# A change to a kernel

A Trainium2 kernel in Tile. Each change is traced through the code before it is run; then its result is given, and at the end why.

## The inputs

From the reference program:

~~~python
D_MODEL = 1024
BATCH = 1
SEQ = 1024
DEPTH = 1
DEC_BATCH = 8
DEC_SEQ = 4
PAST_LEN = 4096
PAGE_SIZE = 128
N_HEADS = 8
KV_HEADS = 2
GROUP = N_HEADS // KV_HEADS
HEAD_DIM = 64
Q_W = N_HEADS * HEAD_DIM
KV_W = KV_HEADS * HEAD_DIM
WINDOW = 128
REL_BUCKETS = 32
REL_MAX_DIST = 128
D_RNN = D_MODEL
RNN_BLOCKS = 16
RNN_BS = D_RNN // RNN_BLOCKS
CONV_W = 4
RG_C = 8.0
D_FF = 4 * D_MODEL
PLE_DIM = 256
EPS = 1e-6
NEG_INF = -1e30
IN_SIZES = (Q_W, KV_W, KV_W, D_RNN, D_RNN, D_MODEL, D_MODEL)
IN_COLS = sum(IN_SIZES)
IN_SPLITS = [int(s) for s in np.cumsum(IN_SIZES)[:-1]]
kernel_name = "hybrid_swa_sink_rglru_decode_step"
~~~

The reference program's inputs, by name, type and shape:

~~~text
x_prompt: float32 [1, 1024, 1024]
x_sample: float32 [8, 4, 1024]
cache_k_win: float32 [1, 8, 128, 2, 64]
cache_v_win: float32 [1, 8, 128, 2, 64]
state_conv: float32 [1, 8, 3, 1024]
state_h: float32 [1, 8, 1024]
p_prompt: float32 [1, 1, 1024, 256]
p_sample: float32 [1, 8, 4, 256]
rel_bias: float32 [32, 8]
norm1_g: float32 [1, 1024]
w_in: float32 [1, 1024, 4864]
q_norm_g: float32 [1, 64]
k_norm_g: float32 [1, 64]
sinks: float32 [1, 8]
w_o_attn: float32 [1, 512, 1024]
conv_w: float32 [1, 4, 1024]
conv_b: float32 [1, 1024]
rg_wa: float32 [1, 16, 64, 64]
rg_ba: float32 [1, 1024]
rg_wx: float32 [1, 16, 64, 64]
rg_bx: float32 [1, 1024]
rg_lambda: float32 [1, 1024]
w_o_rnn: float32 [1, 1024, 1024]
w_out: float32 [1, 1024, 1024]
norm2_g: float32 [1, 1024]
w_up: float32 [1, 1024, 4096]
w_down: float32 [1, 4096, 1024]
ple_norm_g: float32 [1, 1024]
w_ple_gate: float32 [1, 1024, 1024]
w_ple: float32 [1, 256, 1024]
~~~

## The kernel

This version passes the check below. Parts that the changes do not touch are left out, as marked.

~~~python
import heapq
import math
from collections import deque
from contextlib import ExitStack
from itertools import chain
import numpy as np
import concourse.bass as bass
import concourse.tile as tile
from concourse import mybir
from concourse._compat import with_exitstack
F32 = mybir.dt.float32
F32R = mybir.dt.float32r
AF = mybir.ActivationFunctionType
ALU = mybir.AluOpType
P = 128
D = 1024
KT = D // P
NP = 1024
NB, NT = 8, 4
NS = NB * NT
T = NP + NS
CW = T // 3
CH = [(c * CW, CW) for c in range(3)]
TH, CQ = T // 2, T // 4
H, G, HD, WIN = 8, 2, 64, 128
QW, KVW = 512, 128
FF = 4096
# ... lines 28 to 49 left out
class Flow:
    def __init__(self):
        self.now, self.count, self.queue = 0, 0, []
    def later(self, chunks, fn):
        heapq.heappush(self.queue, (self.now + chunks, self.count, fn))
        self.count += 1
    def run(self, steps, chunks=0):
        def resume():
            wait = next(steps, None)
            if wait is not None:
                self.later(wait, resume)
        self.later(chunks, resume)
# ... lines 62 to 69 left out
def trunk(ctx: ExitStack, tc: tile.TileContext, I, O):
    nc = tc.nc
    PE, ACT, DVE, POOL, SP = nc.tensor, nc.scalar, nc.vector, nc.gpsimd, nc.sync
# ... lines 73 to 75 left out
    flow = Flow()
# ... lines 77 to 88 left out
        def tile(shape, dtype, tag, name):
            return homes[tag[0]].tile(shape, dtype, tag=tag, name=name)
# ... lines 91 to 102 left out
    def fetch():
        if coming:
            load, split = coming.popleft()
            raws.append((load(), split))
    def divide():
        if raws:
            raw, split = raws.popleft()
            ready.append(split(raw))
# ... lines 111 to 114 left out
    def split_w(raw, nk, low=DVE, high=ACT.copy):
# ... lines 116 to 118 left out
        low.tensor_tensor(lo[:, :nk, :], raw[:, :nk, :], f32(hi[:, :nk, :]), op=ALU.subtract)
# ... lines 120 to 122 left out
    def use_w(w, c0, nk=KT, r0=0, low=DVE, high=ACT.copy):
        def load():
            raw = raw_tile()
            SP.dma_start(raw[:, :nk, :], w[r0:r0 + nk * P, c0:c0 + P].rearrange("(k p) c -> p k c", p=P))
            return raw
        coming.append((load, lambda raw: split_w(raw, nk, low, high)))
    def use_w_q(w, j):
        def load():
            raw = raw_tile()
            for g in range(G):
                c0 = (4 * g + j) * HD
                SP.dma_start(raw[:, :, g * HD:(g + 1) * HD], w[:, c0:c0 + HD].rearrange("(k p) c -> p k c", p=P))
            return raw
        coming.append((load, lambda raw: split_w(raw, KT)))
    def use_w_att(w, c0):
        def load():
            raw = raw_tile()
            for g in range(G):
                SP.dma_start(raw[g * HD:(g + 1) * HD, :4, :],
                             w[g * 256:(g + 1) * 256, c0:c0 + P].rearrange("(k p) c -> p k c", p=HD))
            return raw
        coming.append((load, lambda raw: split_w(raw, 4)))
    def use_w_rg(j):
        def load():
            raw = raw_tile()
            wr = raw[:, 0:2, :]
            cols = wr.rearrange("p b (h c) -> p (b h) c", h=2)
            for o in (slice(0, HD), slice(HD, P)):
                for name, at in (("rg_wa", slice(0, 4, 3)), ("rg_wx", slice(1, 3))):
                    SP.dma_start(cols[o, at], I[name][0, 2 * j:2 * j + 2].rearrange("b i o -> i b o"))
            return wr
        def split(wr):
            rg = big.tile([P, 4, P], F32R, tag="d5", name="rg")
            ACT.copy(rg[:, 0:2, :], wr)
            POOL.tensor_tensor(rg[:, 2:4, :], wr, f32(rg[:, 0:2, :]), op=ALU.subtract)
            return rg[:, 0:2, :], rg[:, 2:4, :]
        coming.append((load, split))
# ... lines 160 to 164 left out
        use_w_q(w_in, j)
    for j in range(KT):
        use_w(w_in, OFF_GRL + j * P)
    for j in range(KT):
        use_w(w_in, OFF_XR + j * P)
        use_w(w_in, OFF_GR + j * P, high=POOL.tensor_copy)
        use_w_rg(j)
        use_w(w_in, OFF_GA + GA_ORDER[KT - 1 - j] * P)
    for j in GA_ORDER:
        use_w_att(I["w_o_attn"][0], j * P)
    def product(ps, wk, xk, nk):
        for k in range(nk):
            wh, wl = wk(k)
            xh, xl = xk(k)
            PE.matmul(ps, wh, xh, start=k == 0, stop=False)
            PE.matmul(ps, wh, xl, start=False, stop=False)
            PE.matmul(ps, wl, xh, start=False, stop=k == nk - 1)
    def piece(w, xk, nk, c, epilogue, banks=main_bank):
        wh, wl = w
        t0, n = CH[c]
        ps = banks()[:, :n]
        product(ps, lambda k: (wh[:, k, :], wl[:, k, :]),
                lambda k: tuple(a[:, t0:t0 + n] for a in xk(k)), nk)
        epilogue(c, t0, n, ps)
    def linear(xk, nk, epilogue):
        w = weights()
# ... lines 191 to 204 stand in the diff
    POOL.memset(f32(blk), 0.0)
    for g in range(G):
        POOL.memset(f32(blk[g * HD:(g + 1) * HD, g * HD:(g + 1) * HD]), 1.0)
    xa = big.tile([P, KT, T], F32R, tag="a", name="xa")
    xb = big.tile([P, KT, T], F32R, tag="b", name="xb")
    g1 = big.tile([P, T], F32, tag="e5", name="g1")
    xp, xs = I["x_prompt"][0], I["x_sample"].rearrange("b t d -> (b t) d")
    tiles = [(t * P, P) for t in range(8)] + [(NP, NS)]
    def rows(prompt, sample, t0, n):
        return prompt[t0:t0 + n] if t0 < NP else sample
    cx = [big.tile([P, 4, T], F32, tag=f"c{i}", name=f"cx{i}") for i in range(2)]
    xin = [cx[1][:, t, :D] for t in range(4)]
    xin += [big.tile([P, T], F32, tag=f"e{t}", name="xt")[:, :D] for t in range(3)]
    xin += [cx[0][:, t, :D] for t in range(2)]
    squares = cx[0][:, 3, :D]
    xns = list(xin)
    xns[2] = cx[0][:, 2, :D]
    def load_x(t):
        t0, n = tiles[t]
        SP.dma_start(xin[t][:n], rows(xp, xs, t0, n))
    sums, root, tmp = (const1.tile([P, 9], F32, name=n) for n in ("sums", "root", "tmp"))
    POOL.memset(sums, 1.0)
    by_pool = (2, 3, 4, 6, 7)
    def squared(t):
        n = tiles[t][1]
        xt = xin[t][:n]
        ACT.activation(squares[:n], xt, AF.Square, accum_out=sums[:n, t:t + 1])
        if t in by_pool:
            POOL.tensor_tensor(xns[t][:n], xt, g1[:n, :D], op=ALU.mult)
    def roots(a, b):
        ms, r, u = (v[:, a:b] for v in (sums, root, tmp))
        DVE.tensor_scalar(ms, ms, 1.0 / D, EPS, op0=ALU.mult, op1=ALU.add)
        rsqrt(r, ms, u)
# ... lines 238 to 245 left out
    def turned(t):
        t0, n = tiles[t]
        xn = xns[t]
        for h in range(2):
            ps = main_bank() if t == 1 else bank()
            pv = ps.rearrange("p (k t) -> p k t", k=4)[:, :, :n]
            for k in range(4):
                kk = 4 * h + k
                PE.transpose(pv[:, k, :], xn[:n, kk * P:(kk + 1) * P], ident[:n, :n])
            ACT.copy(xa[:, 4 * h:4 * h + 4, t0:t0 + n], pv)
            DVE.tensor_tensor(xb[:, 4 * h:4 * h + 4, t0:t0 + n], pv, f32(xa[:, 4 * h:4 * h + 4, t0:t0 + n]), op=ALU.subtract)
    def xnk(k):
        return xa[:, k, :], xb[:, k, :]
    def col(name, j, n=1):
        return vec[:, vec_at[name] + j:vec_at[name] + j + n]
# ... lines 261 to 264 left out
    vec_at = {"g2": 0, "g3": 8, "cw": 16, "cb": 48, "ba": 56, "bx": 64, "lam": 72}
    def load_vectors():
# ... lines 267 to 269 left out
        for key, name in (("g2", "norm2_g"), ("g3", "ple_norm_g"), ("cw", "conv_w"), ("cb", "conv_b"),
# ... lines 271 to 274 left out
        yield 4
        ps = bank()
        PE.transpose(ps[:, :80], vrow[:80, :], ident[:80, :80])
        DVE.tensor_copy(vec, ps[:, :80])
    qh = big.tile([P, 4, T], F32R, tag="c0", name="qh")
    ql = big.tile([P, 4, T], F32R, tag="c1", name="ql")
    kh = [big.tile([P, T], F32R, tag=f"d{g}", name=f"kh{g}") for g in range(G)]
    kl = [big.tile([P, T], F32R, tag=f"d{2 + g}", name=f"kl{g}") for g in range(G)]
# ... lines 283 to 285 left out
    def project_normalised(tag, gain, dest):
        raw = big.tile([P, T], F32, tag=tag, name="raw")
        def epilogue(c, t0, n, ps):
# ... lines 289 to 293 left out
            sq, ms, r = (f[:, k, :n] for k in range(3))
            ACT.copy(x, ps)
            ACT.activation(hi, x, AF.Square)
            POOL.tensor_tensor(sq, x, x, op=ALU.mult)
            POOL.tensor_tensor(lo, sq, f32(hi), op=ALU.subtract)
            def rest():
# ... lines 300 to 302 left out
                DVE.tensor_scalar(ms, b, 1.0 / HD, EPS, op0=ALU.mult, op1=ALU.add)
                ACT.activation(r, ms, AF.Ln)
                ACT.activation(r, r, AF.Exp, scale=-0.5)
                yield 1
                newton(r, ms, sq)
                DVE.scalar_tensor_tensor(x, x, gain, r, op0=ALU.mult, op1=ALU.mult)
                yield 1
                dest(c, t0, n, x)
            flow.run(rest(), 3 if 3 <= i < 10 else 2)
# ... lines 312 to 316 left out
    def put_k(c, t0, n, kn):
        for g in range(G):
            o, other = halves(g)
            hi, lo = kh[g][:, t0:t0 + n], kl[g][:, t0:t0 + n]
            ACT.copy(hi[o], kn[o])
            ACT.copy(hi[other], kn[o])
            DVE.tensor_tensor(lo[o], kn[o], f32(hi[o]), op=ALU.subtract)
            POOL.tensor_tensor(lo[other], kn[o], f32(hi[o]), op=ALU.subtract)
        if c == 2:
            DVE.tensor_copy(knew, kn[:, n - NS:])
            flow.later(2, lambda: window_out(kn[:, n - NS - WIN:n - NS], knew, "k"))
    def window_out(last, new, which):
        ps = bank()
# ... lines 330 to 340 left out
    s_dram = spill.tile([KT, P, T], F32, name="s_dram")
    def gate_r(j):
        st = stream.tile([P, T], F32, tag="st", name="sgr")
        linear(xnk, KT,
               lambda c, t0, n, ps: ACT.copy(st[:, t0:t0 + n], ps))
        SP.dma_start(s_dram[j], st)
    def put_q(j):
        def put(c, t0, n, qn):
            for g, low in enumerate((DVE, POOL)):
                o, other = halves(g)
                both = (qh, ql)[g][:, j, t0:t0 + n]
                ACT.copy(both[o], qn[o])
                low.tensor_tensor(both[other], qn[o], f32(both[o]), op=ALU.subtract)
            if c == 2:
                DVE.tensor_copy(qnew[:, j, :], qn[:, n - NS:])
        return put
# ... lines 357 to 367 left out
        ps = main_bank()
# ... lines 369 to 373 left out
    def biases():
        for g in range(G):
# ... lines 376 to 378 left out
            bias.append(b)
# ... lines 380 to 386 left out
        yield 2
        nonlocal sb
        sb = const1.tile([P, G, NK], F32, tag="sb", name="sb")
        ps = bank()[:, :G * (WIN + NT + 1)].rearrange("p (g k) -> p g k", g=G)
        PE.matmul(ps, each, few, start=True, stop=True)
# ... lines 392 to 397 left out
    vt = stream.tile([P, T], F32, tag="st", name="vt")
# ... lines 399 to 415 left out
    put_v = lambda c, t0, n, ps: ACT.copy(vt[:, t0:t0 + n], ps)
    held = []
    hold = lambda *a: held.append(a)
    def release(put):
        put(*held.pop(0))
# ... lines 421 to 440 left out
    flow.step()
# ... lines 442 to 453 left out
    flow.step()
# ... lines 455 to 460 left out
    flow.step()
# ... lines 462 to 465 left out
    flow.step()
    piece(w_k, xnk, KT, 2, put_kraw)
    divide()
    flow.step()
    piece(w_v, xnk, KT, 2, put_v)
    flow.step()
    vs = [big.tile([P, 8, P], F32R, tag=f"d{4 + g}", name="vs") for g in range(G)]
    def turn_v():
        for h in range(2):
# ... lines 475 to 478 left out
            for g in range(G):
                o, other = halves(g)
                v = vs[g][:, 4 * h:4 * h + 4, :]
                ACT.copy(v[:, :, o], pv[:, :, o])
                DVE.tensor_tensor(v[:, :, other], pv[:, :, o], f32(v[:, :, o]), op=ALU.subtract)
            yield 1
        window_out(vt[:, NP - WIN:NP], vt[:, NP:], "v")
    flow.run(turn_v(), 1)
    flow.run(load_vectors(), 0)
    flow.run(biases(), 11)
    for j, tag in enumerate(("e7", "e2", "e3", "e6")):
        linear(xnk, KT, project_normalised(tag, qg, put_q(j)))
    def attend():
# ... lines 492 to 519 left out
        def turn(g, b, S):
            ph = big.tile([P, 2, 512], F32R, tag=f"e{4 + 2 * g}", name="ph")
            pl = big.tile([P, 2, 512], F32R, tag=f"e{5 + 2 * g}", name="pl")
            for kb in range(2 if b else 1):
# ... lines 524 to 526 left out
                ACT.copy(ph[:, kb, :], ps)
                DVE.tensor_tensor(pl[:, kb, :], ps, f32(ph[:, kb, :]), op=ALU.subtract)
            return ph, pl
        def values(g, b, parts):
# ... lines 531 to 533 left out
            for kb, kt in enumerate(kts):
                for part in parts:
                    PE.matmul(ps, vs[g][:, kt, :], part[:, kb, :], start=kb == 0 and part is parts[0],
                              stop=kt == b and part is parts[1])
            ACT.copy(sums[o], ps[other])
            DVE.tensor_tensor(sums[o], sums[o], ps[o], op=ALU.add)
        def keep(b):
            q = slice(b * WIN, (b + 1) * WIN)
            v = sums.rearrange("p (j q) -> p j q", j=4)
            ACT.copy(qh[:, :, q], v)
            DVE.tensor_tensor(ql[:, :, q], v, f32(qh[:, :, q]), op=ALU.subtract)
        sums = big.tile([P, 4 * WIN], F32, tag="d7", name="sums")
        S = [None] * G
        for g in range(G):
            S[g] = logits(g, 0)
            yield 1
        for b in range(8):
            parts = [None] * G
            for g in range(G):
# ... lines 553 to 557 left out
                yield 1
            for g in range(G):
                values(g, b, parts[g])
            if b < 7:
                yield 1
        keep(7)
    def attend_samples():
# ... lines 565 to 568 left out
        e4 = big.tile([P, T], F32, tag="e4", name="e4")
# ... lines 570 to 574 left out
        for g in range(G):
# ... lines 576 to 584 left out
            qz.append(z)
        yield 2
        kt = big.tile([P, NB, P], F32, tag="e5", name="kt")
        for h in range(2):
# ... lines 589 to 591 left out
            ACT.copy(kt[:, 4 * h:4 * h + 4, :], ps.rearrange("p (s w) -> p s w", s=4))
        yield 1
        m, nm, den, es = (const1.tile([P, G], F32, tag="s" + n, name=n) for n in ("mx", "nm", "den", "es"))
        for g in range(G):
# ... lines 596 to 608 left out
            yield 1 + g
        ps = bank()
# ... lines 611 to 615 left out
        yield 1
        ps = bank()
        PE.matmul(ps[:, :2 * P], vnew, ptn[:NS], start=True, stop=True)
        pv = ps[:, 2 * P:].rearrange("p (g k) -> p g k", g=G)
        for s in range(NB):
            if s == NB // 2:
                yield 1
            PE.matmul(pv[:, :, s * 16:(s + 1) * 16], cv[:, s, :], pt[:, :, s * 16:(s + 1) * 16], start=True, stop=True)
        yield 1
# ... lines 625 to 629 left out
        for g in range(G):
# ... lines 631 to 635 left out
            for j in range(4):
                ACT.copy(hv[:, :, :, j], av[:, :, :, j])
                DVE.tensor_tensor(lv[:, :, :, j], av[:, :, :, j], f32(hv[:, :, :, j]), op=ALU.subtract)
    lam = col("lam", 0, KT)
# ... lines 640 to 642 left out
    def decay():
        DVE.tensor_scalar(la, lam, -1.0, None, op0=ALU.mult)
        DVE.tensor_tensor(ls, la, lam, op=ALU.max)
        ACT.activation(ls, ls, AF.Sigmoid, scale=-1.0)
        POOL.tensor_scalar(lz, ls, -1.0, 2.0, op0=ALU.mult, op1=ALU.add)
        yield 1
        DVE.reciprocal(lz, lz)
        POOL.tensor_tensor(lz, lz, ls, op=ALU.mult)
        POOL.tensor_tensor(lz2, lz, lz, op=ALU.mult)
        POOL.tensor_scalar(lp, lz2, 1.0 / 17, 1.0 / 15, op0=ALU.mult, op1=ALU.add)
        for d in (13, 11, 9, 7, 5, 3, 1):
            POOL.tensor_tensor(lp, lp, lz2, op=ALU.mult)
            POOL.tensor_scalar(lp, lp, 1.0 / d, None, op0=ALU.add)
            if d in (11, 5):
                yield 1
        POOL.tensor_tensor(lp, lp, lz, op=ALU.mult)
        DVE.tensor_scalar(la, la, 0.0, 8.0, op0=ALU.max, op1=ALU.mult)
        POOL.tensor_scalar(lp, lp, 16.0, None, op0=ALU.mult)
        POOL.tensor_tensor(pc8, lp, la, op=ALU.add)
        POOL.tensor_scalar(nc8, pc8, -1.0, None, op0=ALU.mult)
        POOL.tensor_scalar(nc16, pc8, -2.0, None, op0=ALU.mult)
    flow.run(decay(), 24)
    srow = stream.tile([P, T], F32, tag="st", name="srow")
# ... lines 666 to 669 left out
        ps = bank()
# ... lines 671 to 673 left out
    flow.later(2, turn_state)
    flow.run(chain(attend(), attend_samples()), 2)
    for j in range(KT):
        gate_r(j)
    rnn, open_gates = [], {}
    a_dram = spill.tile([KT, P, T], F32, name="a_dram")
    def recur(j):
        xr = big.tile([P, T], F32, tag="d6", name="xr")
        xsp = const1.tile([P, NB, 7], F32, tag="xsp", name="xsp", bufs=2)
        POOL.memset(xr[:, 0:3], 0.0)
        def put_xr(c, t0, n, ps):
            if c < 2:
                ACT.copy(xr[:, 3 + t0:3 + t0 + n], ps)
            else:
                ACT.copy(xr[:, 3 + t0:3 + NP], ps[:, :n - NS])
                ACT.copy(xsp[:, :, 3:], ps[:, n - NS:].rearrange("p (s t) -> p s t", t=NT))
        POOL.tensor_copy(xsp[:, :, 0:3], state[:, j, :24].rearrange("p (s w) -> p s w", w=3))
        linear(xnk, KT, put_xr)
        xc = big.tile([P, T], F32, tag="d0", name="xc")
        xcs = xc[:, NP:].rearrange("p (s t) -> p s t", t=NT)
        cw = lambda i: col("cw", i * KT + j)
        ACT.activation(xc[:, :NP], xr[:, 3:3 + NP], AF.Identity, scale=cw(3), bias=col("cb", j))
        ACT.activation(xcs, xsp[:, :, 3:7], AF.Identity, scale=cw(3), bias=col("cb", j))
# ... lines 697 to 701 left out
        gl = big.tile([P, T], F32, tag=f"e{j}", name="gl")
        def gates():
            divide()
            rg = ready.popleft()
            xhl = [big.tile([P, T], F32R, tag=f"d{1 + 2 * b}", name="xhl") for b in range(2)]
            for b, low in enumerate((POOL, DVE)):
                o, other = halves(b)
                ACT.copy(xhl[b][o], xc[o])
                low.tensor_tensor(xhl[b][other], xc[o], f32(xhl[b][o]), op=ALU.subtract)
            yield 3
            wh, wl = rg
            rt = big.tile([P, T], F32, tag="d2", name="rt")
            it = big.tile([P, T], F32, tag="d4", name="it")
            for c, (t0, n) in enumerate(CH):
                t = slice(t0, t0 + n)
                for b in range(2):
# ... lines 718 to 721 left out
                    ACT.activation(rt[o, t], ps[o], AF.Sigmoid, bias=col("ba", j)[o])
                    ACT.activation(it[o, t], ps[other], AF.Sigmoid, bias=col("bx", j)[o])
                if c == 1:
                    yield 1
            a = big.tile([P, T], F32, tag="d7", name="a")
            a2 = big.tile([P, T], F32, tag="d1", name="a2")
            ACT.activation(a2, rt, AF.Exp, scale=nc16[:, j:j + 1])
            ACT.activation(a, rt, AF.Exp, scale=nc8[:, j:j + 1])
            ACT.activation(rt, rt, AF.Tanh, scale=pc8[:, j:j + 1])
            POOL.tensor_tensor(it, it, xc, op=ALU.mult)
            yield 1
            DVE.scalar_tensor_tensor(rt, a2, 1.0, rt, op0=ALU.add, op1=ALU.mult)
            yield 1
            ACT.activation(rt, rt, AF.Sqrt)
            DVE.tensor_tensor(rt, rt, it, op=ALU.mult)
            a0 = a[:, NP:].rearrange("p (s t) -> p s t", t=NT)[:, :, 0]
            b0 = rt[:, NP:].rearrange("p (s t) -> p s t", t=NT)[:, :, 0]
            ah = const1.tile([P, NB], F32, tag="ah", name="ah")
            DVE.tensor_tensor(ah, a0, state[:, j, 24:32], op=ALU.mult)
            DVE.tensor_tensor(b0, b0, ah, op=ALU.add)
            DVE.memset(a0, 0.0)
            DVE.tensor_tensor_scan(a, a, rt, 0.0, op0=ALU.mult, op1=ALU.add)
            yield 1
            POOL.tensor_copy(state[:, j, 35:36], a[:, NP - 1:NP])
            POOL.tensor_copy(state[:, j, 24:32], a[:, NP:].rearrange("p (s t) -> p s t", t=NT)[:, :, NT - 1])
            POOL.tensor_tensor(gl, a, gl, op=ALU.mult)
            rnn.append(gl)
        flow.run(gates(), 1)
        linear(xnk, KT,
               lambda c, t0, n, ps: ACT.activation(gl[:, t0:t0 + n], ps, AF.Gelu_apprx_tanh))
        st = stream.tile([P, T], F32, tag="st", name="sga")
        if j < KT - 2:
            linear(xnk, KT,
                   lambda c, t0, n, ps: ACT.copy(st[:, t0:t0 + n], ps))
            SP.dma_start(a_dram[GA_ORDER[KT - 1 - j]], st)
        else:
            linear(xnk, KT,
                   lambda c, t0, n, ps: ACT.activation(st[:, t0:t0 + n], ps, AF.Sigmoid))
# ... lines 760 to 784 stand in the diff
    left = ctx.enter_context(tc.tile_pool(name="left", bufs=1, side="left", reuse_waits="tile"))
    A = [None] * KT
    def load_gate_a(j):
        A[j] = big.tile([P, T], F32, tag=f"d{j}", name="A")
        if j not in open_gates:
            SP.dma_start(A[j], a_dram[j])
    def open_gate_a(j):
        if j not in open_gates:
            ACT.activation(A[j], A[j], AF.Sigmoid)
            open_gates[j] = A[j]
    def last_rows():
        crow = stream.tile([P, T], F32, tag="st", name="crow")
        for h in range(2):
            ps = bank()
            for j in range(4):
                PE.transpose(ps[:36, j * P:(j + 1) * P], state[:, 4 * h + j, :], ident)
            DVE.tensor_copy(crow[:36, h * 512:(h + 1) * 512], ps[:36, :])
        SP.dma_start(O["conv_prompt"][0, 0], crow[32:35, :D])
        SP.dma_start(O["conv_sample"][0].rearrange("s w d -> (s w) d"), crow[0:24, :D])
        SP.dma_start(O["h_prompt"][0], crow[35:36, :D])
        SP.dma_start(O["h_sample"][0], crow[24:32, :D])
    pp, psm = I["p_prompt"][0, 0], I["p_sample"][0].rearrange("b t d -> (b t) d")
    ph, pl = (left.tile([P, 2, T], F32R, tag=f"ring{i}", name="pe") for i in range(2))
    wple = [left.tile([P, 2, D], F32R, tag=f"ring{2 + i}", name="wple") for i in range(2)]
    HALF = [slice(0, TH), slice(TH, T)]
    phases = [("rnn", 0), ("out", 0)] + [(kind, f) for f in range(FF // D) for kind in ("up", "down")]
    FIRST_UP = 2
    place, blocks = {}, {}
    def block_source(ph_, name):
        kind, f = phases[ph_]
        mh_, kh_ = int(name[1]) - 1, int(name[2]) - 1
        w, r0, c0 = {"rnn": (I["w_o_rnn"][0], 0, 0), "out": (I["w_out"][0], 0, 0),
                     "up": (I["w_up"][0], 0, f * D), "down": (I["w_down"][0], f * D, 0)}[kind]
        src = w[r0 + kh_ * 512:r0 + kh_ * 512 + 512, c0 + mh_ * 512:c0 + mh_ * 512 + 512]
        return src.rearrange("(k p) c -> p k c", p=P)
    def load_block(ph_, name):
        i = {"A12": 0, "A11": 1, "A21": 2, "A22": 3}[name]
        if ph_:
            i = place[ph_ - 1, {"A12": "A21", "A11": "A22", "A21": "A11", "A22": "A12"}[name]]
        t = left.tile([P, 4, 512], F32, tag=f"w{i}", name="wblock")
        place[ph_, name], blocks[ph_, name] = i, t
        src = block_source(ph_, name)
        for h in range(2):
            SP.dma_start(t[:, 2 * h:2 * h + 2, :], src[:, 2 * h:2 * h + 2, :])
    def embedding():
# ... lines 830 to 835 left out
        load_block(0, "A12")
        yield 4
        def split(ks, o, ps):
            ACT.copy(ph[:, ks, o], ps)
            DVE.tensor_tensor(pl[:, ks, o], ps, f32(ph[:, ks, o]), op=ALU.subtract)
        ps = bank()
        for k in range(2):
            PE.transpose(ps[:, k * NS:(k + 1) * NS], prow[:, k * P:(k + 1) * P], ident[:NS, :NS])
        split(slice(0, 2), slice(NP, T), ps[:, :2 * NS].rearrange("p (k t) -> p k t", k=2))
        load_block(0, "A11")
        yield 1
        for h in range(2):
            for k in range(2):
# ... lines 849 to 852 left out
                yield 1
        load_block(0, "A21")
        for k in range(2):
            ACT.copy(wple[0][:, k, :], wraw[:, k])
            DVE.tensor_tensor(wple[1][:, k, :], wraw[:, k], f32(wple[0][:, k, :]), op=ALU.subtract)
            yield 1
        load_block(0, "A22")
    e_dram = spill.tile([KT, P, T], F32, name="e_dram")
    def embed(j):
        e = stream.tile([P, T], F32, tag="st", name="e")
        for c in range(4):
            o = slice(c * CQ, (c + 1) * CQ)
            ps = main_bank()[:, :CQ]
            product(ps, lambda k: tuple(w[:, k, j * P:(j + 1) * P] for w in wple), lambda k: (ph[:, k, o], pl[:, k, o]), 2)
            ACT.copy(e[:, o], ps)
            flow.step()
        SP.dma_start(e_dram[j], e)
    def attention_tile(i):
        j = GA_ORDER[i]
        if i + 2 < KT:
            load_gate_a(GA_ORDER[i + 2])
        linear(lambda k: (qh[:, k, :], ql[:, k, :]), 4,
               lambda c, t0, n, ps: DVE.tensor_tensor(A[j][:, t0:t0 + n], open_gates[j][:, t0:t0 + n], ps, op=ALU.mult))
        if i + 1 < KT:
            open_gate_a(GA_ORDER[i + 1])
    load_gate_a(GA_ORDER[0])
    load_gate_a(GA_ORDER[1])
    flow.run(embedding(), 2)
    for i in range(6):
        attention_tile(i)
    last_rows()
    for j in range(KT):
        embed(j)
    ring = [left.tile([P, 2, 2, TH], F32R, tag=f"ring{i}", name=f"ring{i}") for i in range(4)]
    s2 = [stream.tile([P, 4, 2 * P], F32, tag="st", name="s2") for _ in range(2)]
    xc_dram = spill.tile([28, P, 2, TH], F32, name="xc_dram")
    X, xn, shared = [None] * KT, [[None, None] for _ in range(4)], {}
    PRODUCTS = [("A12", "B21"), ("A11", "B11"), ("S2", "T2"), ("S3", "T3"), ("A22", "T4"), ("S1", "T1"), ("S4", "B22")]
    W_HOME = {"A12": "A12", "A11": "A11", "S3": "A21", "A22": "A22", "S1": "A11"}
    B_HOME = {"B21": (1, 0), "B11": (0, 0), "T2": (0, 0), "T3": (0, 1), "T4": (1, 0), "T1": (0, 0), "B22": (1, 1)}
    NPH = len(phases)
    STEPS = 28 * NPH
    def kept_place(j2, th_):
        return f"d{(2, 3, 0, 1)[j2] if th_ == 0 else (5, 7, 4, 6)[j2]}"
    def w_view(ph_, name, p2):
        if name in ("S2", "S4"):
            return s2[p2]
        return blocks[ph_, W_HOME.get(name, name)][:, :, 2 * p2 * P:2 * (p2 + 1) * P]
    def b_view(ph_, k2, kh_, th_):
        kind, f = phases[ph_]
        if kind == "rnn":
# ... lines 904 to 912 stand in the diff
        if at == 0:
            for c in cols:
                ACT.activation(b("A12")[:, :, c], b("A12")[:, :, c], AF.Identity, scale=-1.0)
        elif at == 3:
            for c in cols:
                ACT.activation(b("A11")[:, :, c], b("A11")[:, :, c], AF.Identity, scale=-1.0)
        elif at == 4:
            for c in cols:
                POOL.dma_start(b("A21")[:, :, c], b("A11")[:, :, c], accum_op=ALU.add)
        elif at == 5:
            for p2, c in enumerate(cols):
                SP.dma_start(s2[p2], block_source(ph_, "A22")[:, :, c])
        elif at == 8:
            for p2, c in enumerate(cols):
                POOL.dma_start(s2[p2], b("A21")[:, :, c], accum_op=ALU.add)
        elif at == 13:
            for c in cols:
                SP.dma_start(b("A11")[:, :, c], block_source(ph_, "A21")[:, :, c])
        elif at == 15:
            for c in cols:
                POOL.dma_start(b("A11")[:, :, c], b("A22")[:, :, c], accum_op=ALU.add)
        elif at == 17:
            for p2, c in enumerate(cols):
# ... lines 936 to 953 stand in the diff
        units[u] = [wpool.tile([P, 4, 2 * P], F32R, tag=tag, name=n) for n in ("wuh", "wul")]
        ACT.copy(units[u][0], w_view(ph_, PRODUCTS[q][0], p2))
    def w_low(u):
        ph_, q, p2 = u // 28, u % 28 // 4, u % 4 // 2
        hi, lo = units[u]
        DVE.tensor_tensor(lo, w_view(ph_, PRODUCTS[q][0], p2), f32(hi), op=ALU.subtract)
    def of_product(g):
        return g // 7, g % 7
    def b_sums(g, k2):
        ph_, q = of_product(g)
# ... lines 964 to 976 stand in the diff
        kind, f = phases[ph_]
        r = ring[2 * (g % 2) + k2]
        u = 4 * q + 2 * k2
        if kind == "up" and f:
            for k in range(2):
                SP.dma_start(f32(r[:, k]), xc_dram[u + k])
            return
        src = b_view(ph_, k2, *B_HOME[PRODUCTS[q][1]])
        for i, x in enumerate(src):
            hi, lo = (r[:, :, n, :] if len(src) == 1 else r[:, i, n, :] for n in range(2))
            ACT.copy(hi, x)
            DVE.tensor_tensor(lo, x, f32(hi), op=ALU.subtract)
        if kind == "up":
            for k in range(2):
                SP.dma_start(xc_dram[u + k], f32(r[:, k]))
    x2 = {}
    def x2_parts(j, th_):
        m, p2 = j // 4, j % 4 // 2
        if (m, p2, th_) not in x2:
            row, half = {(0, 0): (p2, 1), (1, 0): (2 + p2, 0), (1, 1): (p2, 0), (0, 1): (2 + p2, 1)}[m, th_]
            x2[m, p2, th_] = (hidden_rows(row, half, F32R, "x2h"),
# ... lines 998 to 1014 stand in the diff
        hi, lo = x2_parts(j, th_)
        DVE.scalar_tensor_tensor(lo, X[j][:, HALF[th_]], col("g3", j), f32(hi), op0=ALU.mult, op1=ALU.subtract)
    def third_gain(j, th_):
        third_high(j, th_)
        third_low(j, th_)
    def evacuate(u, ps):
        ph_, q, p = u // 28, u % 28 // 4, u % 4
        kind, f = phases[ph_]
        def quarter(m, th_):
            r = p + 4 * m
            t = hid[r // 2][th_][:, r % 2] if kind in ("up", "rnn") else X[r][:, HALF[th_]]
# ... lines 1026 to 1057 stand in the diff
                shared[p] = big.tile([P, TH], F32, tag=f"d{4 + p}", name="shared")
                ACT.activation(shared[p].rearrange("p (c n) -> p c n", c=2), ps, AF.Identity, scale=-1.0)
            sh = shared[p].rearrange("p (c n) -> p c n", c=2) if q else None
            for to, op in ([(q11, 0)], [(q11, 0)], [(sh, 1)], [(sh, 0)], [(q21, 1)], [(q22, 1), (q12, 1)], [(q12, 0)])[q]:
                put(to, to, (ALU.subtract, ALU.add)[op])
# ... lines 1063 to 1069 stand in the diff
                       [(q22, ALU.subtract), (q12, ALU.add)], [(q21, ALU.add)],
                       [(q22, ALU.add)] + ([] if last else [(q21, ALU.subtract)]), [(q12, ALU.subtract)])[q]:
            put(to, to, op)
        if last:
            if q == 1:
                flow.later(8, lambda: third_gain(p, 0))
            elif q == 4:
                DVE.tensor_tensor(q21, q21, q22, op=ALU.add)
                flow.later(5, lambda: third_gain(p + 4, 0))
# ... lines 1079 to 1085 stand in the diff
    def load_gate(j):
        if j < 4:
            raw = big.tile([P, 2, TH], F32, tag=kept_place(j, 1), name="graw").rearrange("p h n -> p (h n)")
            raw_gate[j] = raw[:, :D].rearrange("p (k c) -> p k c", k=KT)
        else:
            raw_gate[j] = wpool.tile([P, KT, P], F32, tag="wl", name="graw")
        SP.dma_start(raw_gate[j], I["w_ple_gate"][0, :, j * P:(j + 1) * P].rearrange("(k p) c -> p k c", p=P))
    def split_gate(j):
        if j < 4:
            i = place[NPH - 1, ("A21", "A22", "A11", "A12")[j]]
            w = left.tile([P, 2, KT, P], F32R, tag=f"w{i}", name="gw")
        else:
            w = left.tile([P, 2, KT, P], F32R, tag=f"ring{j - 4}", name="gw")
        gw[j] = w
        ACT.copy(w[:, 0], raw_gate[j])
        DVE.tensor_tensor(w[:, 1], raw_gate[j], f32(w[:, 0]), op=ALU.subtract)
    def prepare(s):
        if s % 2 == 0:
            if 0 <= s + 6 < STEPS:
                w_sums(s + 6)
            if 0 <= s + 4 < STEPS:
                w_high(s + 4)
        elif 0 <= s + 3 < STEPS:
            w_low(s + 3)
    def prepare_b(s):
        g, p = s // 4 + 1, s % 4
        if p in B_AT and 0 <= g < 7 * NPH:
            b_split(g, B_AT[p])
        if p in SUMS_AT:
# ... lines 1115 to 1125 stand in the diff
        u, a = hid[j // 2][th_][:, j % 2], A[j][:, HALF[th_]]
        DVE.tensor_tensor(u, u, sigma_of[j, th_], op=ALU.mult)
        if j < 4 and th_ == 1:
            DVE.tensor_tensor(u, u, a, op=ALU.add)
        else:
            POOL.dma_start(u, a, accum_op=ALU.add)
    def load_residual(j):
        X[j] = big.tile([P, T], F32, tag=f"e{j}", name="X")
        SP.dma_start(X[j], x_dram[j])
    def mean_square(th_):
        o = HALF[th_]
        a = acc.tile([P, 2, 512], F32, tag="acc", name="acc")
        for c in range(2):
            oc = slice(o.start + c * CQ, o.start + (c + 1) * CQ)
            PE.matmul(a[:, c, :CQ], ones, ssq[:, oc], start=True, stop=True)
        DVE.tensor_scalar(ssq[:, o].rearrange("p (c n) -> p c n", c=2), a[:, :, :CQ], 1.0 / D, EPS, op0=ALU.mult, op1=ALU.add)
# ... lines 1142 to 1175 stand in the diff
        prepare_b(s)
    down_sums(-8)
    for s in (-6, -5, -4):
        flow.later(s + 7, lambda s=s: begin(s))
    flow.later(4, lambda: begin(-3))
    for i in (6, 7):
        attention_tile(i)
    flow.finish()
    single.close()
    early.__exit__(None, None, None)
    first_c.__exit__(None, None, None)
    acc = ctx.enter_context(tc.tile_pool(name="acc", bufs=4, space=bass.MemoryType.PSUM, reuse_waits="tile"))
    lower = ctx.enter_context(tc.tile_pool(name="lower", bufs=1, side="right", reuse_waits="tile"))
# ... lines 1189 to 1200 stand in the diff
    for s in range(STEPS):
        ph_, q, p = s // 28, s % 28 // 4, s % 4
        if p == 0 and q >= 3 and ph_ + 1 < NPH:
# ... lines 1204 to 1211 stand in the diff
        for c in range(2):
            ps = a[:, c, :CQ]
            for k in range(4):
                r = ring[2 * (s // 4 % 2) + k // 2][:, k % 2, :, c * CQ:(c + 1) * CQ]
                PE.matmul(ps, wh[:, k, m], r[:, 0, :], start=k == 0, stop=False)
                PE.matmul(ps, wh[:, k, m], r[:, 1, :], start=False, stop=False)
                PE.matmul(ps, wl[:, k, m], r[:, 0, :], start=False, stop=k == 3)
        while pending:
            evacuate(*pending.popleft())
        pending.append((s, a[:, :, :CQ]))
        for work in hooks.pop(s, ()):
            work()
        prepare_b(s)
        left_over = STEPS - s
        if left_over in (26, 25, 24, 23):
            load_gate(26 - left_over)
        elif left_over in (6, 5, 3, 2):
            split_gate({6: 0, 5: 1, 3: 2, 2: 3}[left_over])
        if left_over == 4:
            load_gate(4)
            load_gate(5)
        flow.step()
    embed_order = deque((j, h) for h in range(2) for j in range(KT))
    embedded = deque()
    def load_e():
        if embed_order:
            j, h = embed_order.popleft()
            e = wpool.tile([P, TH], F32, tag="wraw", name="e")
            SP.dma_start(e, e_dram[j, :, HALF[h]])
            embedded.append(e)
# ... lines 1242 to 1247 left out
    def third_norm(th_):
        o = HALF[th_]
        a = acc.tile([P, 2, 512], F32, tag="acc", name="acc")
        for c in range(2):
            oc = slice(o.start + c * CQ, o.start + (c + 1) * CQ)
            PE.matmul(a[:, c, :CQ], ones, ssq2[:, oc], start=True, stop=True)
        DVE.tensor_scalar(ssq2[:, o].rearrange("p (c n) -> p c n", c=2), a[:, :, :CQ], 1.0 / D, EPS, op0=ALU.mult, op1=ALU.add)
        ACT.preload_act_table_set("natural_log_exp_and_others")
        rms[th_] = wpool.tile([P, TH], F32, tag="wh", name="rms3")
        rsqrt(rms[th_], ssq2[:, o], chunk_tmp("t"))
    def write_out(j, parts):
        for tt in parts:
            yo = wpool.tile([P, len(tt), P], F32, tag="wl", name="yo")
            ps = acc.tile([P, 2, 512], F32, tag="acc", name="acc")[:, 0, :]
            n = NS if tt[0] == 8 else P
            for i, t in enumerate(tt):
                PE.transpose(ps[:n, i * P:(i + 1) * P], X[j][:, t * P:t * P + n], ident)
            ACT.copy(yo[:n], ps[:n, :len(tt) * P].rearrange("p (t d) -> p t d", t=len(tt)))
            dst = rows(yp, ys, tt[0] * P, len(tt) * P)[:, j * P:(j + 1) * P]
            SP.dma_start(dst.rearrange("(t p) d -> p t d", p=n), yo[:n])
    def gate_out(j, th_, gt, e, a, cs):
        o = slice(HALF[th_].start + cs[0] * CQ, HALF[th_].start + (cs[-1] + 1) * CQ)
# ... lines 1270 to 1273 left out
        ACT.activation(gt[:, og], gt[:, og], AF.Sigmoid, scale=-0.5)
        DVE.tensor_tensor(gt[:, og], gt[:, og], e[:, og], op=ALU.mult)
        DVE.tensor_tensor(X[j][:, o], X[j][:, o], gt[:, og], op=ALU.add)
    lows = []
    rest = deque((4, 5, 6, 7, 0, 1, 2, 3))
    def second_half(n):
        for _ in range(n):
            j = rest.popleft()
            third_high(j, 1)
            lows.append((j, 1))
    for th_ in range(2):
        for j in range(KT):
# ... lines 1286 to 1290 left out
            gt = stream.tile([P, TH], F32, tag="st", name="gt")
            a = acc.tile([P, 2, 512], F32, tag="acc", name="acc")
# ... lines 1293 to 1306 left out
            if not last:
                gate_out(j, th_, gt, e, a, [0, 1])
                flow.later(2, lambda j=j, t=((0, 1, 2, 3), (4, 5, 6, 7))[th_]: write_out(j, [t, (8,)][:th_ + 1]))
            load_e()
            if th_ == 0:
                if j == 0:
                    for i in range(4):
                        x12, x22 = X[i][:, HALF[1]], X[i + 4][:, HALF[1]]
                        DVE.tensor_tensor(x12, x12, x22, op=ALU.add)
# ... lines 1316 to 1321 left out
            flow.step()
    write_out(KT - 1, [(4, 5), (6, 7), (8,)])
    flow.finish()
# ... lines 1325 to 1333 left out
def kernel(**inputs):
# ... lines 1335 to 1343 left out
    arrays, I, O = {}, {}, {}
    for name, a in given.items():
        arrays[f"in_{name}"] = a
        I[name] = nc.dram_tensor(f"in_{name}", a.shape, mybir.dt.from_np(a.dtype), kind="ExternalInput").ap()
    for name, shape in _OUTS:
        O[name] = nc.dram_tensor(f"out_{name}", shape, F32, kind="ExternalOutput").ap()
# ... lines 1350 to 1353 left out
~~~

## The check

Each version is built for the chip and then run in the instruction-level simulator with its race detector on. The run must end, and the outputs must be finite and agree with the reference within bounds. A version can fail by a data race, a semaphore race, a deadlock, NaN or inf, wrong values, a read of memory that it has not written, or a refusal by the build. The simulator fills memory that was never written with NaN and refuses most reads of bytes that still belong to an earlier tile. Tile gives a tile its slot at its first write; tiles of one tag take their slots in the order in which the code first writes them, while other ready work may be reordered; a deadlock over slots is found when the kernel is built. The race detector takes semaphore waits and drains, with what follows from them, as order. Queue order serves between TensorE's matmuls and transposes, except in the row-tile case below; on another engine it does not order a compute instruction's write after an earlier compute instruction's read, whatever the distance. It also counts as data races, when nothing orders them, two engines on one PSUM bank and 32-partition quadrant, reads included; two matmuls from different row tiles of one tiling mode into one bank and quadrant; and two Pool instructions in which different Q7 cores both read or both write the same 16 partitions, the cores being counted from each operand's start partition. A wait on an engine's compute instruction covers its earlier compute instructions. Most reads of SBUF or PSUM bytes last written under another tensor's name are refused, padding included.

## Change 1, to the kernel above

~~~diff
--- before.py
+++ after.py
@@ -191,14 +191,14 @@
         for c in range(3):
             piece(w, xk, nk, c, epilogue)
             flow.step()
-    def rsqrt(r, ms, u):
+    def rsqrt(r, ms, u, to=None):
         ACT.activation(r, ms, AF.Ln)
         ACT.activation(r, r, AF.Exp, scale=-0.5)
-        newton(r, ms, u)
-    def newton(r, ms, u):
+        newton(r, ms, u, to)
+    def newton(r, ms, u, to=None):
         DVE.tensor_tensor(u, r, ms, op=ALU.mult)
         DVE.tensor_tensor(u, u, r, op=ALU.mult)
-        DVE.scalar_tensor_tensor(r, u, 3.0, r, op0=ALU.subtract, op1=ALU.mult)
+        DVE.scalar_tensor_tensor(r if to is None else to, u, 3.0, r, op0=ALU.subtract, op1=ALU.mult)
     ACT.preload_act_table_set("natural_log_exp_and_others")
     ident = const.tile([P, P], F32, name="ident")
     blk = const1.tile([P, P], F32R, name="blk")
@@ -760,25 +760,33 @@
             open_gates[GA_ORDER[KT - 1 - j]] = st
     x_dram = spill.tile([KT, P, T], F32, name="x_dram")
     def turn_x():
-        for j in range(KT):
+        def load(j):
             xi = big.tile([P, T], F32, tag="e7", name="xi")[:, :D].rearrange("p (t d) -> p t d", t=8)
             xj = const.tile([NS, P], F32, tag="xj", name="xj")
             SP.dma_start(xi, xp[:, j * P:(j + 1) * P].rearrange("(t p) d -> p t d", p=P))
             SP.dma_start(xj, xs[:, j * P:(j + 1) * P])
-            yield 2
+            return xi, xj
+        xi, xj = load(0)
+        yield 3
+        for j in range(KT):
             xo = big.tile([P, T], F32, tag="e6", name="xo")
             for h in range(2):
                 ps = bank()
                 for t in range(4):
                     PE.transpose(ps[:, t * P:(t + 1) * P], xi[:, 4 * h + t, :], ident)
                 ACT.copy(xo[:, h * 512:(h + 1) * 512], ps)
-                yield 1
+                if h == 0:
+                    yield 1
             ps = bank()
             PE.transpose(ps[:, :NS], xj, ident[:NS, :NS])
             ACT.copy(xo[:, NP:], ps[:, :NS])
+            if j + 1 < KT:
+                xi, xj = load(j + 1)
+            yield 1
             SP.dma_start(x_dram[j], xo)
+            yield 3
     for j in range(KT):
-        if j == 2:
+        if j == 1:
             flow.run(turn_x(), 1)
         recur(j)
     first_ab.__exit__(None, None, None)
@@ -904,9 +912,12 @@
             return [rnn[4 * kh_ + 2 * k2 + i][:, HALF[th_]] for i in range(2)]
         return [(xn if kind == "up" else hid)[k2 + 2 * kh_][th_]]
     units = {}
+    def later_up(ph_):
+        kind, f = phases[ph_]
+        return kind == "up" and f > 0
     def down_sums(s):
         ph_, at = divmod(s + 8, 28)
-        if not 0 <= ph_ < NPH or phases[ph_][0] == "up":
+        if not 0 <= ph_ < NPH or later_up(ph_):
             return
         b = lambda n: blocks[ph_, n]
         cols = [slice(0, 256), slice(256, 512)]
@@ -936,18 +947,17 @@
                 POOL.dma_start(s2[p2], b("A12")[:, :, c], accum_op=ALU.add)
     def w_sums(u):
         ph_, q, p2 = u // 28, u % 28 // 4, u % 4 // 2
-        if phases[ph_][0] != "up":
+        if not later_up(ph_):
             return
-        eng = POOL if phases[ph_][1] == 0 else DVE
         v = lambda n: w_view(ph_, n, p2)
         if q == 1:
-            eng.tensor_tensor(v("A21"), v("A11"), v("A21"), op=ALU.subtract)
+            DVE.tensor_tensor(v("A21"), v("A11"), v("A21"), op=ALU.subtract)
         elif q == 2:
-            eng.tensor_tensor(v("S2"), v("A22"), v("S3"), op=ALU.subtract)
+            DVE.tensor_tensor(v("S2"), v("A22"), v("S3"), op=ALU.subtract)
         elif q == 5:
-            eng.tensor_tensor(v("A11"), v("S2"), v("A11"), op=ALU.add)
+            DVE.tensor_tensor(v("A11"), v("S2"), v("A11"), op=ALU.add)
         elif q == 6:
-            eng.tensor_tensor(v("S2"), v("A12"), v("S2"), op=ALU.subtract)
+            DVE.tensor_tensor(v("S2"), v("A12"), v("S2"), op=ALU.subtract)
     def w_high(u):
         ph_, q, p2 = u // 28, u % 28 // 4, u % 4 // 2
         tag = ("wraw", "wh", "wl")[u // 2 % 3]
@@ -964,13 +974,19 @@
         kind, f = phases[ph_]
         if kind == "up" and f:
             return
+        by_dma = kind != "down"
         for b11, b12, b21, b22 in zip(*(b_view(ph_, k2, kh_, th_) for kh_, th_ in ((0, 0), (0, 1), (1, 0), (1, 1)))):
             if q == 2:
                 DVE.tensor_tensor(b12, b22, b12, op=ALU.subtract)
                 DVE.tensor_tensor(b11, b12, b11, op=ALU.add)
+            elif q == 3 and by_dma:
+                ACT.activation(b11, b11, AF.Identity, scale=-1.0)
+                POOL.dma_start(b21, b11, accum_op=ALU.add)
+            elif q == 4 and by_dma:
+                POOL.dma_start(b11, b22, accum_op=ALU.add)
             elif q == 4:
                 DVE.tensor_tensor(b21, b21, b11, op=ALU.subtract)
-            elif q == 5:
+            elif q == 5 and not by_dma:
                 DVE.tensor_tensor(b11, b22, b11, op=ALU.subtract)
     def b_split(g, k2):
         ph_, q = of_product(g)
@@ -998,17 +1014,17 @@
                               big.tile([P, 2, TH], F32R, tag=kept_place(2 * m + p2, th_), name="x2l"))
         return tuple(t[:, j % 2] for t in x2[m, p2, th_])
     summed = set()
-    def squares(j, th_):
+    def squares(j, th_, eng):
         x, o = X[j][:, HALF[th_]], HALF[th_]
         if th_ in summed:
             s = chunk_tmp("t")
             ACT.activation(s, x, AF.Square)
-            POOL.tensor_tensor(ssq2[:, o], ssq2[:, o], s, op=ALU.add)
+            eng.tensor_tensor(ssq2[:, o], ssq2[:, o], s, op=ALU.add)
         else:
             ACT.activation(ssq2[:, o], x, AF.Square)
             summed.add(th_)
     def third_high(j, th_):
-        squares(j, th_)
+        squares(j, th_, POOL)
         x = X[j][:, HALF[th_]]
         ACT.activation(x2_parts(j, th_)[0], x, AF.Identity, scale=col("g3", j))
     def third_low(j, th_):
@@ -1026,32 +1042,25 @@
             return t.rearrange("p (c n) -> p c n", c=2)
         q11, q12, q21, q22 = (quarter(m, th_) for m in range(2) for th_ in range(2))
         put = lambda to, of, op: DVE.tensor_tensor(to, of, ps, op=op)
-        if kind == "up":
-            if q == 0:
-                ACT.copy(q11, ps)
+        if kind in ("rnn", "up"):
+            sign = 1.0 if later_up(ph_) else -1.0
+            add, neg = ALU.add, ALU.add if later_up(ph_) else ALU.subtract
+            if q < 2:
+                ACT.activation((q11, q12)[q], ps, AF.Identity, scale=sign)
+            for to, of, op in ([], [(q11, q11, neg)], [(q12, q12, add)], [(q22, q12, neg)], [(q21, q22, add)],
+                               [(q22, q22, add), (q12, q12, add)], [(q12, q12, neg)])[q]:
+                put(to, of, op)
+            if q not in (1, 4, 5, 6):
                 return
-            if q == 1:
-                ACT.copy(q12, ps)
-            for to, of in (None, [(q11, q11)], [(q12, q12)], [(q22, q12)], [(q21, q22)], [(q22, q22), (q12, q12)], [(q12, q12)])[q]:
-                put(to, of, ALU.add)
-            h = {1: q11, 4: q21, 5: q22, 6: q12}.get(q)
-            if h is not None:
-                def squared_relu():
-                    ACT.activation(h, h, AF.Relu)
-                    ACT.activation(h, h, AF.Square)
-                flow.later(1, squared_relu)
-            return
-        if kind == "rnn":
-            if q == 0:
-                ACT.activation(q11, ps, AF.Identity, scale=-1.0)
+            th_ = int(q > 4)
+            if kind == "rnn":
+                mix(p + 4 * (q in (4, 5)), th_)
                 return
-            if q == 1:
-                ACT.activation(q12, ps, AF.Identity, scale=-1.0)
-            for to, of, op in (None, [(q11, q11, 0)], [(q12, q12, 1)], [(q22, q12, 0)], [(q21, q22, 1)],
-                               [(q22, q22, 1), (q12, q12, 1)], [(q12, q12, 0)])[q]:
-                put(to, of, (ALU.subtract, ALU.add)[op])
-            if q in (1, 4, 5, 6):
-                mix(p + 4 * (q in (4, 5)), q > 4)
+            h, r = (q12, q11, q21, q22)[(6, 1, 4, 5).index(q)], ssq[:, HALF[th_]].rearrange("p (c n) -> p c n", c=2)
+            def squared_relu():
+                DVE.scalar_tensor_tensor(h, h, 0.0, r, op0=ALU.max, op1=ALU.mult)
+                ACT.activation(h, h, AF.Square, scale=0.5)
+            flow.later(1, squared_relu)
             return
         if kind == "out":
             if q == 1:
@@ -1063,7 +1072,8 @@
             for r, th_ in {2: ((p, 1),), 3: ((p + 4, 0), (p + 4, 1))}.get(q, ()):
                 POOL.dma_start(X[r][:, HALF[th_]], shared[p], accum_op=ALU.add)
             if q in (1, 4, 5, 6):
-                flow.later(1, lambda: squares(p + 4 * (q in (4, 5)), int(q > 4)))
+                j, th_ = p + 4 * (q in (4, 5)), int(q > 4)
+                flow.later(1, lambda: (squares(j, th_, DVE), scaled_row(j, th_)))
             return
         last = ph_ == NPH - 1
         for to, op in ([(q11, ALU.subtract)], [(q11, ALU.subtract), (q22, ALU.subtract)], [(q22, ALU.add)],
@@ -1079,7 +1089,7 @@
     def differences(p):
         x12, x21, x22 = X[p][:, HALF[1]], X[p + 4][:, HALF[0]], X[p + 4][:, HALF[1]]
         for x in (x12, x21):
-            POOL.tensor_tensor(x, x, x22, op=ALU.subtract)
+            DVE.tensor_tensor(x, x, x22, op=ALU.subtract)
     B_AT = {0: 0, 1: 1}
     SUMS_AT = {3: 0, 0: 1}
     gw, raw_gate = {}, {}
@@ -1115,11 +1125,11 @@
             gg = g + 1 if p == 3 else g
             if 0 <= gg < 7 * NPH:
                 b_sums(gg, SUMS_AT[p])
-    def loads_gate(j, th_):
-        sig = sigmas[len(sigma_of) % 4]
-        sigma_of[j, th_] = sig
-        SP.dma_start(sig, s_dram[j, :, HALF[th_]])
-    def opens_gate(j, th_):
+    sigma_of = {}
+    def load_sigma(j, th_, place):
+        sigma_of[j, th_] = place
+        SP.dma_start(place, s_dram[j, :, HALF[th_]])
+    def sigmoid(j, th_):
         ACT.activation(sigma_of[j, th_], sigma_of[j, th_], AF.Sigmoid)
     def mix(j, th_):
         th_ = int(th_)
@@ -1142,34 +1152,30 @@
         ACT.preload_act_table_set("natural_log_exp_and_others")
     def second_norm(th_):
         mean_square(th_)
-        rsqrt(hid[2 + th_][0][:, 0], ssq[:, HALF[th_]], hid[2 + th_][0][:, 1])
-    def scaled_rows(j2, th_):
-        xn[j2][th_] = big.tile([P, 2, TH], F32, tag=kept_place(j2, th_), name="xn")
-        for i in range(2):
-            j = 2 * j2 + i
-            DVE.scalar_tensor_tensor(xn[j2][th_][:, i], X[j][:, HALF[th_]], g2h[:, j:j + 1], hid[2 + th_][0][:, 0],
-                                     op0=ALU.mult, op1=ALU.mult)
+        rsqrt(hid[2 + th_][0][:, 0], ssq[:, HALF[th_]], hid[2 + th_][0][:, 1], ssq[:, HALF[th_]])
+    def scaled_row(j, th_):
+        if xn[j // 2][th_] is None:
+            xn[j // 2][th_] = big.tile([P, 2, TH], F32, tag=kept_place(j // 2, th_), name="xn")
+        ACT.activation(xn[j // 2][th_][:, j % 2], X[j][:, HALF[th_]], AF.Identity, scale=col("g2", j))
     def hidden_rows(j2, th_, dtype, name):
         return lower.tile([P, 2, TH], dtype, tag=f"h{j2}{th_}", name=name)
     hooks = {}
     def hook(s, fn, *args):
         hooks.setdefault(s, []).append(lambda: fn(*args))
-    sigma_of = {}
-    for q, m, th_ in ((1, 0, 0), (4, 1, 0), (5, 1, 1), (6, 0, 1)):
-        for p in range(4):
-            hook(4 * q + p - 2, loads_gate, p + 4 * m, th_)
-            hook(4 * q + p, opens_gate, p + 4 * m, th_)
-    for j in range(KT):
-        hook(18 + j, load_residual, j)
-    hook(28 + 21, second_norm, 0)
-    hook(28 + 22, scaled_rows, 2, 0)
-    hook(28 + 23, scaled_rows, 3, 0)
-    hook(28 + 25, scaled_rows, 0, 0)
-    hook(28 + 26, scaled_rows, 1, 0)
+    for j in range(4):
+        hook(2 + j, sigmoid, j, 0)
+        hook(10 + j, load_sigma, j + 4, 0, rnn[j][:, HALF[1]])
+        hook(12 + j, lambda j=j: load_sigma(j + 4, 1, sigmas[j]))
+        hook(14 + j, sigmoid, j + 4, 0)
+        hook(15 + j, load_sigma, j, 1, rnn[j + 4][:, HALF[0]])
+        hook(18 + j, sigmoid, j + 4, 1)
+        hook(21 + j, load_residual, j)
+        hook(22 + j, sigmoid, j, 1)
+        hook(26 + j, load_residual, j + 4)
+        hook(84 + j, differences, j)
+    hook(28 + 23, second_norm, 0)
     hook(28 + 30, summed.clear)
-    hook(56 + 1, second_norm, 1)
-    for s, j2 in ((2, 2), (2, 0), (3, 3), (3, 1)):
-        hook(56 + s, scaled_rows, j2, 1)
+    hook(56 + 2, second_norm, 1)
     def begin(s):
         prepare(s)
         down_sums(s)
@@ -1189,12 +1195,12 @@
     late = ctx.enter_context(tc.tile_pool(name="late", bufs=1, side="right", reuse_waits="tile"))
     ones = late.tile([P, P], F32, name="ones")
     POOL.memset(ones, 1.0)
-    g2h = late.tile([P, KT], F32, name="g2h")
-    DVE.tensor_scalar(g2h, col("g2", 0, KT), -0.5, None, op0=ALU.mult)
     ssq2 = ssq = late.tile([P, T], F32, name="ssq")
     temps = deque(late.tile([P, TH], F32, name=f"t{i}") for i in range(2))
     sigmas = [*temps, *(ssq[:, o] for o in HALF)]
     hid = [[hidden_rows(j2, h, F32, "hid") for h in range(2)] for j2 in range(4)]
+    for j in range(4):
+        load_sigma(j, 0, sigmas[j])
     begin(-2)
     begin(-1)
     pending = deque()
@@ -1204,8 +1210,6 @@
             load_block(ph_ + 1, {3: "A12", 4: "A11", 5: "A21", 6: "A22"}[q])
         prepare(s)
         down_sums(s)
-        if ph_ == FIRST_UP and q > 3 and p % 2 == 0 and q < 6:
-            differences(2 * (q - 4) + p // 2)
         a = acc.tile([P, 2, 512], F32, tag="acc", name="acc")
         wh, wl = units[s // 2 * 2]
         m = slice(s % 2 * P, (s % 2 + 1) * P)
~~~

### Trace

1. The hunks, in order.
- `rsqrt`/`newton`: optional destination `to` for the last DVE operation.
- `turn_x`: next `xi`/`xj` load is issued earlier. Tags `e7`, `e6`, `xj`, DRAM `x_dram`. It starts at `j == 1`, with new yields.
- `later_up`, `down_sums`, `w_sums`: the first up phase (phase 2) takes the DMA weight sums on `w*` tags and `s2`.
- `b_sums`: rnn, out and up0 sum with ACT negation and accumulating DMAs on `rnn`, `hid`, `xn`.
- `squares(eng)`, `evacuate`: merged rnn/up branch, relu scaled by `ssq`, and `scaled_row` from the out phase.
- `differences`: POOL to DVE, and its place moves to hooks 84..87.
- `load_sigma`/`sigmoid`: new places in `sigmas` and in dead halves of `rnn`.
- `second_norm`, `scaled_row`, hooks, removal of `g2h`, and four early sigma loads.

2. `newton`. It computes u = r·ms, then u·r, then `to = (u-3)*r`. With `to` equal to ms, ms was last read two operations earlier, so the overwrite is harmless, and Tile orders the DVE operations. The result is -2/sqrt(ms), now in `ssq[:, HALF[th_]]`. Other callers leave `to` as None.

3. `turn_x` timing. Count chunks from the start of recur(1). The load comes at 1, and `yield 3` leads to 4. Each j spends 1+1+3 = 5, so j=0 runs at 4, 5, 6; j=3 at 19, 20, 21; j=7 at 39, 40, 41, with its store at 41. Each recur has three `linear` calls, which is 9 chunks. recur(6) starts at 45 and first writes `gl` on `e6` at about 48. recur(7) needs `e7` later still. All stores precede that, and `load_residual` comes long after. Within the generator, `load(j + 1)` follows every transpose of `xi` and `xj`, so a one-slot tag has its old readers already in the program. `xo` is rewritten 3 chunks after its store is issued. These close.

4. Does the earlier start meet attention on `e6`/`e7`? `turn(g, b, S)` uses e4..e7. Attention starts 2 chunks into the 24 chunks of `gate_r`. With the printed yields (2, then 3 per b) it takes about 25, so it ends near chunk 27 or a little later. recur(1) begins at 24+9 = 33, and the `e7` load comes at 34. `attend_samples` shows e4 and e5, but the tags of `z` and of others are in lines left out, and it may run past 34. Nothing printed puts it on e6 or e7. This remains a residual risk, not a finding.

5. Weights of phase 2. `down_sums(s)` has `at = (s+8) % 28`. For ph 2, at 0 is s=48, and `A12` was loaded at s=40. At 3 (s=51) it negates `A11`, loaded at 44. At 4 (s=52) it adds into `A21`, loaded at the top of s=48. At 5 (s=53) it refills `s2`; out's S4 was last read by `w_low(54)` at s=51. At 8 (s=56) it adds A21 into s2, before `w_high(64)` at s=60. At 13 (s=61) it reloads A11; `w_low(62)` ran at s=59. At 17 (s=65) it touches s2 after `w_low(66)` at s=63. Every reuse follows its last reader.

6. Evacuation signs. The former rnn list was q11=-ps; q12=-ps and q11-=ps; q12+=; q22=q12-ps; q21=q22+ps; q22+= and q12+=; q12-=. The new list with sign=-1 and neg=subtract gives exactly these. With `later_up` true all are additions, as the former up list. up0 now has both the rnn weights and the rnn signs, so they agree.

7. `b_sums`. Before: b11=T2, b21-=T2, b11=b22-T2. Now q=3 sets b11=-T2 and adds it into b21; q=4 adds b22 into b11, giving b22-T2. Is T2 still wanted when negated? T2's splits are at s=4 and 5 of a phase; the q=3 sums run at s=7 (k2=0) and s=8 (k2=1). T4 is split at 12 and 13, after the DMA at 7 and 8. T1 is split at 16 and 17, after the q=4 sums at 11 and 12. The sums saved to `xc_dram` are the same combinations of the B blocks as before, so later ups agree on them. Both DMA sides are F32 and the issuer is POOL: the Trainium skill's DMA page allows accumulation only there. It warns that an accumulate beside another access loses data unless the earlier completion is waited for; these are tile accesses, whose waits Tile generates.

8. Sigma places.
- (j,0), j<4: loaded before the loop, sigmoid at 2+j, mixed by evacuation at 5+j.
- (j+4,0): loaded at 10+j into `rnn[j]` half 1. That is T3, split at s=8 (rows 0,1) and 9 (rows 2,3), and no later sum reads b12. Sigmoid at 14+j, mix at 17+j.
- (j+4,1): into `sigmas[j]` at 12+j, after mix 5+j; sigmoid 18+j, mix 21+j. The lambda binds j by default.
- (j,1): into `rnn[j+4]` half 0 at 15+j. That is T4, split at 12 and 13. Sigmoid 22+j, mix 25+j.
Each is written before its read. `rnn` has all 8 entries when the hooks are made, since dozens of steps follow recur(7).

9. `load_residual` on tag `e{j}`. X[j] at 21+j: rnn[j] was last used by the T1 splits at 16/17 and by mix at 17+j. X[j+4] at 26+j: B22 splits at 20/21, and mix at 25+j. Out's evacuation of unit 28+p at s=29+p forms `X[p+4]`, which exists from 26+p. For p=3 that is 29 against 32. No tile is used after its slot passes on.

10. `scaled_row`. Rows 0..3, th 0 go to d2, d3 from about s=33; A[2] and A[3] are last mixed at s=27 and 28. Rows 4..7 th 0 go to d0, d1 after q4. For th 1, d4, d6 (q5) and d5, d7 (q6) follow `shared`, whose last reader is the DMA at q3. Up0's first split reads xn[2][0] at s=52; its rows are written by s=48. The q2 sums at s=59 want th 1, written by s=56. The closure's `j, th_` are local to one evacuate call, which returns there.

11. Norm and relu. `second_norm(0)` at s=51 follows the q4 squares at 48. Its scratch `hid[2][0]` was split as T4 at s=40 and is next written by up0 q4. `second_norm(1)` at 58 follows the squares at 56 and uses `hid[3][0]`, also free. The first relu is near s=61, th 0; th 1 waits for q5. max(h,0)·(-2/σ), then Square with scale 0.5, gives relu(h/σ)², and `g2` is in `scaled_row`. Is `ssq` spoiled while later ups read it? `ssq2` is the same tile, but after the second norm it is rewritten only by `third_high` and `third_norm`, in the last down and later, after the last up. `summed` is cleared at 58, after the last out square.

12. `differences(p)` runs at hook 84+p. The first down evacuation of that p is at 85+p, and the last read of X by `scaled_row` is at 56. Once per p, and in time. The DVE relu operands are SBUF F32 `[P,2,CQ]` and start at partition 0. `g2h` has no printed user left.

13. Weighing. No printed line yields a fault. The riskiest new accesses are the sigma loads into halves of `rnn`, closed by the splits at s=8/9 and 12/13 and by the X loads at 21+j and 26+j. The remaining doubt is the unseen tags of `attend_samples` against the earlier `turn_x`. The forecast is that the version passes.

Verdict before the run: it passes the check (chance of passing: 83 in 100).

### Result

The version passed the check. It also gave the right result on a Trainium2 chip.

## Why change 1 passed

A near version deadlocked:

~~~text
DeadlockException: Deadlock detected!
Tile sig_6423 (needed by I-6424, InstDMACopy from kernel.py::897) is waiting for a slot of tag 'e4' of pool 'ev' (bufs=1); all of that tag's slots are held by gl_4466.
Tile acc_6786 (needed by I-6787, InstMatmult from kernel.py::1222) is waiting for a slot of tag 'acc' (without tag= or offset=, a tile's tag is its name) of pool 'acc' (bufs=4); all of that tag's slots are held by acc_6649, acc_6677, acc_6711, acc_6749.
If the tiles on a line above must be live at the same time, raise bufs= for their tag or give some of them another tag.
  line 1356, in kernel: with _tile.TileContext(nc) as tc:
~~~

From that version to this one (the hunks that bear on the fault; 2 others are left out):

~~~diff
--- before.py
+++ after.py
@@ -892,10 +892,4 @@
     for j in range(KT):
         embed(j)
-    sigma_of, big_sigma = {}, []
-    for j in range(4, KT):
-        sig = big.tile([P, T], F32, tag=f"e{j}", name="sig")
-        SP.dma_start(sig, s_dram[j])
-        big_sigma.append(sig)
-        sigma_of |= {(j, th_): sig[:, HALF[th_]] for th_ in range(2)}
     ring = [left.tile([P, 2, 2, TH], F32R, tag=f"ring{i}", name=f"ring{i}") for i in range(4)]
     s2 = [stream.tile([P, 4, 2 * P], F32, tag="st", name="s2") for _ in range(2)]
@@ -1132,9 +1126,10 @@
             if 0 <= gg < 7 * NPH:
                 b_sums(gg, SUMS_AT[p])
-    def load_sigma(j, th_):
-        sigma_of[j, th_] = sigmas[j]
-        SP.dma_start(sigmas[j], s_dram[j, :, HALF[th_]])
-    def sigmoid(t):
-        ACT.activation(t, t, AF.Sigmoid)
+    sigma_of = {}
+    def load_sigma(j, th_, place):
+        sigma_of[j, th_] = place
+        SP.dma_start(place, s_dram[j, :, HALF[th_]])
+    def sigmoid(j, th_):
+        ACT.activation(sigma_of[j, th_], sigma_of[j, th_], AF.Sigmoid)
     def mix(j, th_):
         th_ = int(th_)
@@ -1169,10 +1164,13 @@
         hooks.setdefault(s, []).append(lambda: fn(*args))
     for j in range(4):
-        hook(2 + j, lambda j=j: sigmoid(sigma_of[j, 0]))
-        hook(6 + 2 * j, load_residual, j)
-        hook(8 + 2 * j, lambda j=j: sigmoid(big_sigma[j]))
-        hook(10 + j, load_sigma, j, 1)
-        hook(18 + j, lambda j=j: sigmoid(sigma_of[j, 1]))
-        hook(24 + j, load_residual, j + 4)
+        hook(2 + j, sigmoid, j, 0)
+        hook(10 + j, load_sigma, j + 4, 0, rnn[j][:, HALF[1]])
+        hook(12 + j, lambda j=j: load_sigma(j + 4, 1, sigmas[j]))
+        hook(14 + j, sigmoid, j + 4, 0)
+        hook(15 + j, load_sigma, j, 1, rnn[j + 4][:, HALF[0]])
+        hook(18 + j, sigmoid, j + 4, 1)
+        hook(21 + j, load_residual, j)
+        hook(22 + j, sigmoid, j, 1)
+        hook(26 + j, load_residual, j + 4)
         hook(84 + j, differences, j)
     hook(28 + 23, second_norm, 0)
~~~

The likeliest break is a slot on tags `e0`..`e7`. `gl` holds those tags as `rnn[j]`, and phase 0 reads it through `b_view` inside the main loop. A new tile on such a tag should be first written after the code's last reader of `gl`: if it is written ahead of a reader that depends on SP loads behind that write, the build deadlocks.

The near version wrote `sig` on `e4`..`e7` before that loop. The message says `sig_6423`, needed by an `InstDMACopy`, waits for `e4`, held by `gl_4466`. The splits and sums that release `gl` come later in code. Likely the SP loads behind it, sigmas among them, stalled too, so evacuation stopped and four `acc` tiles stayed held.

Here no new tile is made: `hook(10 + j, load_sigma, j + 4, 0, rnn[j][:, HALF[1]])` and `hook(15 + j, load_sigma, j, 1, rnn[j + 4][:, HALF[0]])` reuse halves of `rnn` after their T3 splits (s=8, 9) and T4 splits (12, 13). The next tile on each tag is `X`: `load_residual` at 21+j follows the T1 splits (16, 17) and mix 17+j, and at 26+j follows the B22 splits (20, 21) and mix 25+j. The near version's `load_residual` at 6+2j preceded the T1 splits of `rnn[j]` for j up to 3 on `b_view` as printed; the message does not name it.

The slot rule comes from the check and the message.

The trace in hindsight. The forecast was right. Steps 8 and 9 decided it: load, sigmoid and mix times for every sigma, and 21+j and 26+j for `X`, all recount correctly. 

Step 4 rested on left-out lines: attention's start at 2 plus 25 chunks against the `e7` load at 34, with the tags of `attend_samples` partly unseen. The pass settles the build and simulator side of that doubt, and the chip run gave the right result. Step 5 skipped at 15 (s=63), which adds A22 into A11 after the reload at s=61 and is ordered by the tile accesses.

To carry over. When a tile is moved onto a tag that a long-lived tile still holds, list the last code-order reader of the old tile, splits and sums in later loop trips included, and check that the new tile's first write comes after it. Reusing a dead half of the old tile avoids the slot wait, provided that half's last reader has already been written.
